# A change to a kernel

A Trainium2 kernel in Tile. Each change is traced through the code before it is run; then its result is given, and at the end why.

## The inputs

From the reference program:

~~~python
D_MODEL = 2048
BATCH = 1
SEQ = 256
DEPTH = 1
GRID_W = 64
GM_GROUPS = 8
GM_HEAD = 128
GM_WIDTH = GM_GROUPS * GM_HEAD
CHUNK = 128
NA_HEADS = 16
NA_HEAD_DIM = 64
NA_WIDTH = NA_HEADS * NA_HEAD_DIM
NA_KR = 8
NA_KC = 16
N_BRANCH = 2
IN_COLS = 2 * GM_WIDTH + 3 * NA_WIDTH + N_BRANCH * D_MODEL
D_FF = 5504
CONV_W = 3
RMS_EPS = 1e-6
LN_EPS = 1e-5
NEG_INF = -1e30
kernel_name = "hybrid_gmlp_natten_convffn_encoder"
_drawn_inputs = setup_inputs
def setup_inputs(seed: int = 0) -> dict:
    key = jax.random.key(seed)
    ks = jax.random.split(key, 17)
    f32 = jnp.float32
    n = lambda k, s: jax.random.normal(k, s, f32)
    return {
        "x": n(ks[0], (BATCH, SEQ, D_MODEL)),
        "norm_mix": 1.0 + 0.1 * n(ks[1], (DEPTH, D_MODEL)),
        "w_in": n(ks[2], (DEPTH, D_MODEL, IN_COLS)) * D_MODEL ** -0.5,
        "gm_ln_g": 1.0 + 0.1 * n(ks[3], (DEPTH, GM_WIDTH)),
        "gm_ln_b": 0.01 * n(ks[4], (DEPTH, GM_WIDTH)),
        "gm_w_s": n(ks[5], (DEPTH, GM_GROUPS, CHUNK, CHUNK)) * CHUNK ** -0.5,
        "gm_b_s": 1.0 + 0.1 * n(ks[6], (DEPTH, GM_GROUPS, CHUNK)),
        "na_rpb": 0.5 * n(ks[7], (DEPTH, NA_HEADS, 2 * NA_KR - 1, 2 * NA_KC - 1)),
        "w_branch": n(ks[8], (DEPTH, GM_WIDTH + NA_WIDTH, D_MODEL)) * GM_WIDTH ** -0.5,
        "w_out": n(ks[9], (DEPTH, D_MODEL, D_MODEL)) * D_MODEL ** -0.5,
        "norm_ffn": 1.0 + 0.1 * n(ks[10], (DEPTH, D_MODEL)),
        "w_up": n(ks[11], (DEPTH, D_MODEL, 2 * D_FF)) * D_MODEL ** -0.5,
        "conv_k": n(ks[12], (DEPTH, CONV_W, 2 * D_FF)) * CONV_W ** -0.5,
        "conv_b": 0.01 * n(ks[13], (DEPTH, 2 * D_FF)),
        "w_down": n(ks[14], (DEPTH, D_FF, D_MODEL)) * D_FF ** -0.5,
        "norm_final": 1.0 + 0.1 * n(ks[15], (D_MODEL,)),
    }
def setup_inputs(seed=0):
    import zlib
    import numpy as np
    out = dict(_drawn_inputs(seed))
    spreads = {}
    factors = {'gm_ln_b': 8.0, 'conv_b': 8.0}
    for name, (base, spread) in spreads.items():
        noise = np.random.default_rng([zlib.crc32(name.encode()), seed]).standard_normal(out[name].shape)
        drawn = base * np.exp(spread * noise) if base else spread * noise
        out[name] = __import__('jax').numpy.asarray(drawn.astype(out[name].dtype))
    for name, factor in factors.items():
        out[name] = (out[name] * factor).astype(out[name].dtype)
    return out
~~~

## The kernel

This version passes the check below. Parts that the changes do not touch are left out, as marked.

~~~python
from contextlib import ExitStack
import concourse.bass as bass
import concourse.tile as tile
from concourse import mybir
from concourse._compat import with_exitstack
from concourse.masks import make_identity
F32 = mybir.dt.float32
F32R = mybir.dt.float32r
AF = mybir.ActivationFunctionType
OP = mybir.AluOpType
AX = mybir.AxisListType
PSUM = bass.MemoryType.PSUM
T = 256
D = 2048
NT = T // 128
KD = D // 128
GMW = 1024
GMG = 8
HEADS = 16
NAW = 1024
DFF = 5504
NF = DFF // 128
IN_COLS = 2 * GMW + 3 * NAW + 2 * D
U0, V0, Q0, K0, VA0, GA0, GB0 = 0, 1024, 2048, 3072, 4096, 5120, 7168
RPB_R, RPB_C = 15, 31
NEG = -1e30
ROWS = T // 64
NBLK = 4
WIN = 32
WIN0 = (0, 8, 24, 32)
UNION = 40
HPG = 4
RUN = (ROWS - 1) * RPB_C + WIN
RMS_EPS = 1e-6
LN_EPS = 1e-5
LOAD_AHEAD = 5
SPLIT_AHEAD = 3
WAKE = 17
V_QUADS, V_ORDER = ((5, 6), (0, 1, 6, 7, 8, 9, 10, 11, 12, 13, 2, 3, 4, 5, 14, 15))
VA_QUADS, VA_ORDER = ((2, 4, 6), (6, 7, 0, 1, 2, 3, 10, 11, 4, 5, 14, 15, 12, 13, 8, 9))
X_TURN = ((0, 0), (3, 1), (1, 2), (4, 2), (5, 3), (2, 4), (6, 6), (7, 9))
SPLIT_TO = (3, 4, 4, 7, 8, 8, 11, 12, 12)
STATS_AT, NORM_AT, LN_AT, LATE_AT, ATTN_AT = ((7, 8, 10, 11, 13, 14, 15, 16), 17, 31, 33, 2)
LOAD_ROWS, LOAD_WS, LOAD_LN, LOAD_LATE = ((8, 11, 14, 17), 30, (24, 26, 28), 20)
GELU_AT = (21, 18)
X_SUMS = ((1, 3, 4), (2, 6, 9), (6, 18, 19))
GATE_PAIRS = (2, 4, 6)
GATE_QUADS = ((2, 4, 6), (1, 3, 5))
GATE_ORDER = (tuple(range(16)), (0, 1, 4, 5, 2, 3, 8, 9, 6, 7, 12, 13, 10, 11, 14, 15))
OUT_PAIRS = (3, 5)
OUT_QUADS = ((3, 5), (1, 3))
OUT_ORDER = (tuple(range(16)), (0, 1, 6, 7, 2, 3, 10, 11, 4, 5, 8, 9, 12, 13, 14, 15))
TURN_X2 = (13, 1)
Y_GAP = 224
DOWN_PAIRS = (3, 5, 7, 9, 10, 12, 14, 16, 17, 19)
DOWN_QUADS = (DOWN_PAIRS, (2, 4, 6, 8, 9, 11, 13, 14, 16, 18))
@with_exitstack
def trunk_kernel(ctx, tc, x, x_t, vecs, w_in, ln_g, ln_b, w_st, b_s, rpb, w_branch, w_out, w_up, w_down,
# ... lines 59 to 61 left out
    def pool(name, side="left", bufs=1, space=None):
        kw = {} if space is None else {"space": space}
        st = ExitStack()
        p = st.enter_context(tc.tile_pool(name=name, bufs=bufs, side=side, reuse_waits="tile", **kw))
        return p, st
    def keep(name, side="left", bufs=1, space=None):
        p, st = pool(name, side, bufs, space)
        ctx.push(st)
        return p
    psum = keep("psum", bufs=8, space=PSUM)
    const = keep("const")
    wpool = keep("weights")
    tmp = keep("tmp")
    hpool = keep("hT")
    ypool, y_st = pool("yT", "right")
    junk = tmp.tile([128, 512], F32, name="junk")
    def bank():
        return psum.tile([128, 512], F32, name="bank")
    pieces = []
    def plan(src, row0, nk, blocks):
        first = len(pieces)
        for k in range(0, nk, 2):
            pieces.append((src, row0 + k * 128, min(2, nk - k), blocks, 128 * src.shape[-1]))
        return first
    def plan_wide(src, row0, order, c0):
        first = len(pieces)
        for k in order:
            pieces.append((src, row0 + k * 128, 2, (c0, 512, 1, 0), 512))
        return first
    raw, split_t = {}, {}
    whole, units = {}, {}
    n_loaded = [0]
    n_split = [0]
    def load_to(n):
        while n_loaded[0] < min(n, len(pieces)):
# ... lines 97 to 102 left out
            w = wpool.tile([128, 2, 512], F32, name="wraw", bufs=LOAD_AHEAD)
# ... lines 104 to 107 left out
            elif nb == 1:
                nc.sync.dma_start(
                    w[:, :kn, :cn],
                    bass.AP(tensor=src.tensor, offset=src.offset + r0 * ld + c0,
                            ap=[[ld, 128], [step, kn], [1, cn]]))
            else:
                for b in range(nb):
                    nc.sync.dma_start(
                        w[:, :kn, b * cn:(b + 1) * cn],
                        bass.AP(tensor=src.tensor, offset=src.offset + r0 * ld + c0 + b * cs,
                                ap=[[ld, 128], [step, kn], [1, cn]]))
            raw[i] = w
            if i in whole:
                whole[i] = w
    def split_to(n):
        while n_split[0] < min(n, len(pieces)):
# ... lines 124 to 127 left out
            h = wpool.tile([128, 2, 512], F32R, name="whi", bufs=SPLIT_AHEAD + 1)
            l = wpool.tile([128, 2, 512], F32R, name="wlo", bufs=SPLIT_AHEAD + 1)
            m = cn * nb
            def part(k):
                nc.scalar.activation(h[:, k, :m], w[:, k, :m], AF.Copy)
                nc.vector.tensor_sub(l[:, k, :m], w[:, k, :m], h[:, k, :m].bitcast(F32))
# ... lines 134 to 147 left out
    def at(i, f):
        tasks.setdefault(i, []).append(f)
    cur = [0]
    def run_tasks(i):
        while tasks.get(i):
            tasks[i].pop(0)()
    def begin(i):
        cur[0] = i
        load_to(i + LOAD_AHEAD)
        if i < len(SPLIT_TO):
            run_tasks(i)
            split_to(SPLIT_TO[i])
        else:
            split_to(i + SPLIT_AHEAD + 1)
            run_tasks(i)
    def natural(src, row0, nk, c0, cn, acts, done):
        n0 = plan(src, row0, nk, (c0, cn, 1, 0))
        return ("nat", n0, nk, cn, acts, done)
    def stationary(src, row0, nk, c0, cn, nb, cs, acts, done):
        n0 = plan(src, row0, nk, (c0, cn, nb, cs))
        return ("ws", n0, nk, cn * nb, acts, done)
    def spread_products(g, ps, i, h, l):
        kind, n0, nk, m, acts, done = g
        k0 = 2 * (i - n0)
        def high(k):
            for b, p in enumerate(ps):
                nc.tensor.matmul(p, h[:, k - k0, b * 128:(b + 1) * 128], acts(k), start=k == 0, stop=k == nk - 1)
        def low(k):
            for b, p in enumerate(ps):
                nc.tensor.matmul(p[:, :T], l[:, k - k0, b * 128:(b + 1) * 128], acts(k)[:, 0, :],
                                 start=False, stop=False)
# ... lines 179 to 188 left out
    def products(g, ps, i, b, h, l):
        kind, n0, nk, m, acts, done = g
        k0 = 2 * (i - n0)
        for kk in range(min(2, nk - k0)):
# ... lines 193 to 199 left out
            nc.tensor.matmul(p, xl, h[:, kk, :m], start=False, stop=False)
            nc.tensor.matmul(p, xh, l[:, kk, :m], start=False, stop=sp)
    lows = []
    def run_group(g, by_block=0):
        kind, n0, nk, m, acts, done = g
        nblk = NT if kind == "nat" else m // 128
        n1 = n0 + (nk + 1) // 2
        ps = None
        for i in range(n0, n1 - by_block):
            begin(i)
            h, l = split_t.pop(i)
# ... lines 211 to 215 left out
            for b in range(nblk):
                products(g, ps, i, b, h, l)
        if not by_block:
            done(ps, n1)
            return
        for b in range(nblk):
            for i in range(n1 - by_block, n1):
                if b == 0:
                    begin(i)
                products(g, ps, i, b, *split_t[i])
            done(ps, b)
    def wide(src, row0, order, c0, acts, quads, room, done, sums=None, odd=None, stored=None, split_room=None):
        n0 = plan_wide(src, row0, order, c0)
        boxes = {}
        for n, q in enumerate(quads):
            i = n0 + 2 * q
            own = odd if odd and n % 2 else split_room or room
            whole[i] = whole[i + 1] = None
            units[i], units[i + 1] = 1, 2
            b = boxes[q] = {}
            if stored:
                b["acts"] = {}
                at(i - 4, lambda b=b, k=order[2 * q]: stored(k // 2, b["acts"]))
            else:
                b["acts"] = sums[order[2 * q]]
            at(i - 3, lambda i=i, b=b: weight_sums(i, b, room))
            at(i - 2, lambda b=b, own=own: weight_sums_split(b, own))
        return ("wide", n0, order, acts, quads, boxes, done)
    def sum_acts_at(i, j, box, pair, room, name, early=False):
        at(i, lambda: act_sums(pair(), box, room, early))
        at(j, lambda: act_sums_split(box, room, name))
    def triple(p, x, h, l, st, sp):
        xh, xl = x
        nc.tensor.matmul(p, xh, h, start=st, stop=False)
        nc.tensor.matmul(p, xl, h, start=False, stop=False)
        nc.tensor.matmul(p, xh, l, start=False, stop=sp)
    def act_blocks(w, a11, a21, a12, a22):
        s3, n1, p2, s4 = (w[:, n * 128:(n + 1) * 128] for n in range(4))
        nc.vector.tensor_sub(s3, a11, a21)
        nc.vector.tensor_sub(n1, a22, a21)
        nc.vector.tensor_add(p2, n1, a11)
        nc.vector.tensor_sub(s4, a12, p2)
    def act_sums(a, box, room, early):
        w = room("f", F32)
        f = w[:, 0].rearrange("p (k t) -> p k t", k=2)
        if early:
            for kk in range(2):
                nc.scalar.activation(f[:, kk], xr[:, 2 * a + kk], AF.Copy, scale=gmix[:, 2 * a + kk:2 * a + kk + 1])
        else:
            nc.vector.tensor_add(f, a[:, :, 0, :].bitcast(F32), a[:, :, 1, :].bitcast(F32))
        act_blocks(w[:, 1], *(f[:, k, t * 128:(t + 1) * 128] for k in range(2) for t in range(2)))
        box["w"] = w
    def act_sums_split(box, room, name):
        w = box.pop("w")
        o = room(name, F32R)
        nc.scalar.activation(o[:, 0], w[:, 1], AF.Copy)
        nc.vector.tensor_sub(o[:, 1], w[:, 1], o[:, 0].bitcast(F32))
        box["s"] = sums_of(o)
    def sums_of(o):
        return [(o[:, 0, n * 128:(n + 1) * 128], o[:, 1, n * 128:(n + 1) * 128]) for n in range(4)]
    def weight_sums(i, box, room):
        r0, r1 = whole.pop(i), whole.pop(i + 1)
        t13, t24 = room("t13", F32), room("t24", F32)
        nc.vector.tensor_add(t13[:, 0], r0[:, 0], r0[:, 1])
        nc.vector.tensor_add(t24[:, 1], t13[:, 0], r1[:, 1])
        nc.vector.tensor_add(t13[:, 1], r0[:, 1], r1[:, 1])
        nc.vector.tensor_add(t24[:, 0], r1[:, 0], t24[:, 1])
        box["w"] = (t13, t24)
    def weight_sums_split(box, room):
        u = []
        for name, t in zip(("13", "24"), box.pop("w")):
            h, l = room("h" + name, F32R), room("l" + name, F32R)
            nc.scalar.activation(h, t, AF.Copy)
            nc.vector.tensor_sub(l, t, h.bitcast(F32))
            u.append((h, l))
        box["t"] = {1: [x[:, 0] for x in u[0]], 3: [x[:, 1] for x in u[0]],
                    2: [x[:, 1] for x in u[1]], 4: [x[:, 0] for x in u[1]]}
    def run_wide(g, tail=0):
        kind, n0, order, acts, quads, boxes, done = g
        n1 = n0 + len(order)
        P = C = None
        def x_of(k, t):
            a = acts(k)
            return a[:, 0, t * 128:(t + 1) * 128], a[:, 1, t * 128:(t + 1) * 128]
        def plain(i, t, c):
            h, l = split_t[i]
            triple(C[t][c], x_of(order[i - n0], t), h[:, c], l[:, c], i == n0, i == n1 - 1)
        for i in range(n0, n1 - tail):
            begin(i)
            q, r = divmod(i - n0, 2)
            if C is None:
                c = [bank() for _ in range(4)]
                C = [c[:2], c[2:]]
            if q not in quads:
                for t, c in ((0, 0), (0, 1), (1, 0), (1, 1)) if i > 1 else ((0, 0), (1, 0), (0, 1), (1, 1)):
                    plain(i, t, c)
                split_t.pop(i)
                continue
            st, sp = q == quads[0], q == quads[-1]
            k, k1 = order[2 * q:2 * q + 2]
            if r == 0:
                if st:
                    P = [bank() for _ in range(4)]
                (h0, l0), (h1, l1) = split_t[i], split_t[i + 1]
                triple(P[0], x_of(k, 0), h0[:, 0], l0[:, 0], st, sp)
                triple(C[0][0], x_of(k1, 0), h1[:, 0], l1[:, 0], False, False)
                triple(C[0][1], boxes[q]["acts"]["s"][3], h1[:, 1], l1[:, 1], False, False)
                split_t.pop(i)
                split_t.pop(i + 1)
                continue
            S, W = boxes[q]["acts"]["s"], boxes[q]["t"]
            triple(P[1], S[1], *W[1], st, sp)
            triple(P[3], S[0], *W[3], st, sp)
            triple(P[2], S[2], *W[2], st, sp)
            triple(C[1][0], x_of(k1, 1), *W[4], False, False)
            if sp:
                done[0](P, i)
        if not tail:
            done[1](C, n1)
            return
        for t in range(NT):
            for c in range(2):
                for i in range(n1 - tail, n1):
                    if t == 0 and c == 0:
                        begin(i)
                    plain(i, t, c)
                done[1](C, t, c)
    def finish_tasks():
        i = cur[0] + 1
        while any(tasks.values()):
            run_tasks(i)
            i += 1
    ident = const.tile([128, 128], F32)
    make_identity(nc, ident)
    xin, xin_st = pool("xin")
    xs = xin.tile([128, NT, D], F32)
    xr = xin.tile([128, KD, T], F32, name="xr")
    def load_x(c0, n):
        nc.sync.dma_start(xs[:, :, c0:c0 + n],
                          bass.AP(tensor=x.tensor, offset=x.offset + c0, ap=[[D, 128], [128 * D, NT], [1, n]]))
    def load_xt(k, n, queue=None):
        (queue or nc.sync).dma_start(xr[:, k:k + n], x_t[:, k:k + n])
    gmix = const.tile([128, KD], F32)
    gffn = const.tile([128, KD], F32)
    ck = const.tile([128, 4, 2 * NF], F32)
    nc.scalar.dma_start(gmix, vecs[:, 0:KD])
    load_xt(1, 1, nc.scalar)
    def load_late():
        nc.sync.dma_start(gffn, vecs[:, KD:2 * KD])
        nc.sync.dma_start(ck.rearrange("p a b -> p (a b)"), vecs[:, 2 * KD:])
    def load_ws():
        nc.sync.dma_start(gm_pool["wsT"], w_st)
    one = const.tile([128, 1], F32)
    nc.vector.memset(one, 1.0)
    def sqrt_ready():
        nc.scalar.activation(one, one, AF.Sqrt)
    sqrt_ready()
    wake = bank()
    def keep_awake(n):
        for _ in range(n):
            nc.tensor.transpose(wake[:, :128], ident, ident)
    keep_awake(WAKE)
    def rstd(name, ssum, n, eps):
        w = ssum.shape[-1]
        a = const.tile([128, w], F32, name=name + "_a")
        r = const.tile([128, w], F32, name=name + "_r")
        s = const.tile([128, w], F32, name=name + "_s")
        nc.vector.tensor_scalar(a, ssum, 1.0 / n, float(eps), op0=OP.mult, op1=OP.add)
        nc.scalar.activation(s, a, AF.Sqrt)
        nc.vector.reciprocal(r, s)
        nc.vector.tensor_mul(s, r, r)
        nc.vector.tensor_mul(s, s, a)
        nc.vector.tensor_scalar(s, s, -0.5, 1.5, op0=OP.mult, op1=OP.add)
        nc.vector.tensor_mul(r, r, s)
        return r
    def bcast_cols(r):
        rb = const.tile([128, T], F32, name="rb")
        p = bank()
        for t in range(NT):
            nc.tensor.matmul(p[:, t * 128:(t + 1) * 128], r[:, t:t + 1].to_broadcast([128, 128]), ident,
                             start=True, stop=True)
        nc.scalar.activation(rb, p[:, :T], AF.Copy)
        return rb
    def split_pair(p, dsts, gs):
        for kk in range(2):
            nc.scalar.activation(dsts[kk][:, 0, :], p[:, kk * T:(kk + 1) * T], AF.Copy,
                                 scale=1.0 if gs is None else gs[:, kk:kk + 1])
        for kk in range(2):
            hi, lo, v = dsts[kk][:, 0, :].bitcast(F32), dsts[kk][:, 1, :], p[:, kk * T:(kk + 1) * T]
            if gs is None:
                nc.vector.tensor_sub(lo, v, hi)
            else:
                nc.vector.scalar_tensor_tensor(lo, v, gs[:, kk:kk + 1], hi, op0=OP.mult, op1=OP.subtract)
    def split_plain(p, dst):
        nc.scalar.activation(dst[:, 0, :], p, AF.Copy)
        nc.vector.tensor_sub(dst[:, 1, :], p, dst[:, 0, :].bitcast(F32))
    def new_pair(p, name):
        t = p.tile([128, 2, 2, T], F32R, name=name)
        pair_of[p, name] = t
        return [t[:, kk] for kk in range(2)]
# ... lines 416 to 418 left out
    x_pairs = [pair_of[hpool, f"h{c}"] for c in range(KD // 2)]
    def x_split(k):
        a, g = xT[k], gmix[:, k:k + 1]
        nc.scalar.activation(a[:, 0, :], xr[:, k], AF.Copy, scale=g)
        nc.vector.scalar_tensor_tensor(a[:, 1, :], xr[:, k], g, a[:, 0, :].bitcast(F32), op0=OP.mult, op1=OP.subtract)
    def x_chunk(c):
        for k in (2 * c, 2 * c + 1):
            x_split(k)
    yT = []
    first_rooms = ("t13", "t24", "h13", "h24", "l13", "l24", "s0", "s1", "s2")
    def first_room(name, dt):
        return ypool.tile([128, 2, 512], dt, name=f"y{first_rooms.index('t13' if name == 'f' else name)}")
    def open_y():
        for k in range(KD // 2):
            yT.extend(new_pair(ypool, f"y{k}"))
        ypool.tile([128, Y_GAP // 4], F32, name="gap")
# ... lines 435 to 437 left out
    def post_sums(P, x, spare):
        p1, p5, p6, p7 = P
        (x11, x12), (x21, x22) = x
        nc.scalar.activation(x11, p1, AF.Copy)
        nc.vector.tensor_sub(spare, x11, p6)
        nc.vector.tensor_add(x12, p5, spare)
        nc.vector.tensor_add(x21, p7, spare)
        nc.vector.tensor_add(x22, p5, x21)
    def add_sums(ps, x):
        for t in range(NT):
            for c in range(2):
                (nc.vector.tensor_sub if c else nc.vector.tensor_add)(x[t][c], ps[t][c], x[t][c])
    def ev_v_sums(P, i):
        def go():
            v = gm_pool["v"] = [gm_pool["p"].tile([128, GMW], F32, name=f"vg{t}") for t in range(NT)]
            gm_pool["v4"] = [[v[t][:, c * 512:(c + 1) * 512] for c in range(2)] for t in range(NT)]
            post_sums(P, gm_pool["v4"], junk)
        at(i + 1, go)
    def ev_v(ps, i):
        add_sums(ps, gm_pool["v4"])
        su = gm_pool["sum"] = const.tile([128, NT], F32, name="vsum")
        def gelu(t):
            v = gm_pool["v"][t]
            nc.scalar.activation(v, v, AF.Gelu_apprx_tanh, scale=st1["r"][:, t:t + 1], accum_out=su[:, t:t + 1])
        for t in range(NT):
            at(GELU_AT[t], lambda t=t: gelu(t))
        at(LN_AT, ln_stats)
    def ln_stats():
        i = cur[0]
        nm = const.tile([128, NT], F32, name="nmu")
        s2 = const.tile([128, NT], F32, name="vs2")
        s4 = const.tile([128, NT, 2], F32, name="vs4")
        nr = const.tile([128, NT], F32, name="nmr")
        su = gm_pool["sum"]
        nc.vector.tensor_scalar(nm, su, -1.0 / GMW, None, op0=OP.mult)
        box = {}
        def squares(t):
            for c in range(2):
                nc.scalar.activation(junk, gm_pool["v"][t][:, c * 512:(c + 1) * 512], AF.Square,
                                     bias=nm[:, t:t + 1], accum_out=s4[:, t, c:c + 1])
        def scale():
            nc.vector.tensor_add(s2, s4[:, :, 0], s4[:, :, 1])
            box["r"] = rstd("ln", s2, GMW, LN_EPS)
            nc.vector.tensor_mul(nr, nm, box["r"])
        def normal(t):
            v = gm_pool["v"][t]
            nc.scalar.activation(v, v, AF.Identity, scale=box["r"][:, t:t + 1], bias=nr[:, t:t + 1])
        def affine(t):
            v = gm_pool["v"][t]
            nc.vector.tensor_mul(v, v, gm_pool["g"])
            nc.vector.tensor_add(v, v, gm_pool["b"])
# ... lines 489 to 494 left out
    def ev_u(j):
        def done(ps, i):
            G = gm_pool["p"]
            if j == 0:
                gm_pool["u"] = [G.tile([128, T], F32, name=f"u{b}") for b in range(8)]
# ... lines 500 to 502 left out
            def act():
                for b in range(4):
                    nc.scalar.activation(gm_pool["u"][j * 4 + b], us[b], AF.Gelu_apprx_tanh)
# ... lines 506 to 509 left out
    def combine(ps):
        outs = []
        bs = []
        for p in ps:
            t = tmp.tile([128, T], F32, name="tb", bufs=3)
            nc.scalar.activation(t, p[:, T:], AF.Copy)
            a = tmp.tile([128, T], F32, name="ta", bufs=6)
            nc.vector.tensor_add(a, p[:, :T], t)
            outs.append(a)
        return outs
    def mix(g):
        p = bank()
        for t in range(NT):
            nc.tensor.matmul(p[:, t * 128:(t + 1) * 128], gm_pool["v"][t][:, g * 128:(g + 1) * 128],
                             gm_pool["wsT"][:, g, :], start=True, stop=True)
        y = gm_pool["p"].tile([128, T], F32, name="ya", bufs=1)
        for t in range(NT):
            nc.vector.tensor_add(y[:, t * 128:(t + 1) * 128], p[:, t * 128:(t + 1) * 128], gm_pool["bs"][:, g, :])
        nc.vector.tensor_mul(y, y, gm_pool["u"][g])
        split_plain(y, yT[g])
    at_pool = {}
    def ev_va_sums(P, i):
        def go():
            va = at_pool["va"] = [first_room(n, F32) for n in ("t13", "t24")]
            at_pool["va4"] = [[v[:, c] for c in range(2)] for v in va]
            post_sums(P, at_pool["va4"], junk)
        at(i + 1, go)
# ... lines 537 to 539 left out
        def scale():
            for t in range(NT):
                nc.scalar.activation(va[t], va[t], AF.Copy, scale=st1["r"][:, t:t + 1])
        def windows(r):
            for b in range(NBLK):
                c0 = (r % 2) * 64 + WIN0[b]
                nc.gpsimd.dma_start(at_pool["v"][r * WIN:(r + 1) * WIN, b, :],
                                    va[r // 2][c0:c0 + WIN].rearrange("p a b -> p (a b)"))
# ... lines 548 to 551 left out
    def in_blocks(t):
        return t.rearrange("p (r b c) -> p b c r", r=ROWS, b=NBLK)[:, :, ::-1, ::-1]
    def packed(t):
        return t.rearrange("p (b c r) -> p b c r", b=NBLK, r=ROWS)
    def ev_qk(j):
        def done(ps, i):
            a = combine(ps)
            rows_of = (slice(0, 64), slice(64, 128))
            def spread(b):
                A = at_pool["p"]
                q, k, hp = a[b], a[2 + b], 2 * j + b
                KL = at_pool["kl"]
                nc.vector.tensor_mul(q, q, st1["rb"])
                nc.vector.tensor_mul(k, k, st1["rb"])
                Q, K = [], []
                for s in range(2):
                    own, oth = rows_of[s], rows_of[1 - s]
                    qs = A.tile([128, T], F32R, name=f"qs{s}")
                    ks = A.tile([128, T], F32R, name=f"ks{s}")
# ... lines 571 to 582 left out
    def bias_start(i, g):
        A = at_pool["p"]
        runs = []
        def load(b, r):
            t, half = divmod(b, 2)
            if b % 2 == 0 and r == 0:
                runs.append(A.tile([128, HPG, 128], F32, name=f"run{t}"))
            nc.gpsimd.dma_start(
                runs[t][half * 64 + r:half * 64 + 64:ROWS, :, :RUN],
                bass.AP(tensor=rpb.tensor,
                        offset=rpb.offset + (g * HPG * RPB_R + ROWS + r) * RPB_C + WIN0[b] - 16 * b,
                        ap=[[1, 16], [RPB_R * RPB_C, HPG], [1, RUN]]))
# ... lines 595 to 603 left out
            def select(dst, src, n, side):
                sign, base, k0, k1 = side
                nc.gpsimd.affine_select(out=dst[:, :, k0:k1], in_=src[:, :, k0:k1] if src is dst else src,
                                        pattern=[[0, n], [4 * sign, k1 - k0]], compare_op=OP.is_ge, fill=NEG,
                                        base=base + 4 * sign * k0, channel_multiplier=sign)
# ... lines 609 to 615 left out
        def mask(t):
            if t == 0:
                at_pool["bias", g] = A.tile([128, NT, HPG, 128], F32, name="bias")
            for b in (2 * t, 2 * t + 1):
                keep_window(b)
# ... lines 621 to 624 left out
    def attend(hp, i):
        A = at_pool["p"]
        box = {}
        def scores():
            Q, K, KL = at_pool.pop(("qk", hp))
# ... lines 630 to 637 left out
            sc = A.tile([128, 2, NT, 128], F32, name="sc", bufs=2)
# ... lines 639 to 647 left out
            mx = const.tile([128, 2, NT], F32, name="mx", bufs=2)
            sm = const.tile([128, 2, NT], F32, name="sm", bufs=2)
# ... lines 650 to 653 left out
        def soft():
            sc, mx, sm = box["p"], box["mx"], box["sm"]
            for s in range(2):
                for t in range(NT):
                    nc.scalar.activation(sc[:, s, t, :], sc[:, s, t, :], AF.Exp, bias=mx[:, s, t:t + 1],
                                         accum_out=sm[:, s, t:t + 1])
            nc.vector.reciprocal(sm, sm)
        def weigh():
            sc, sm = box["p"], box["sm"]
            for s in range(2):
                for t in range(NT):
                    nc.vector.tensor_scalar(sc[:, s, t, :], sc[:, s, t, :], sm[:, s, t:t + 1], None, op0=OP.mult)
        def turn():
            sc = box["p"]
            pT = A.tile([128, 2, NT, 128], F32, name="pT", bufs=1)
            pp = bank()
            for s in range(2):
                for t in range(NT):
                    c = (s * NT + t) * 128
                    nc.tensor.transpose(pp[:, c:c + 128], sc[:, s, t, :], ident)
            nc.scalar.activation(pT.rearrange("p a b c -> p (a b c)"), pp, AF.Copy)
            box["pT"] = pT
        def apply():
            pT = box["pT"]
            pp = bank()
            for b in range(NBLK):
# ... lines 680 to 694 left out
    def gate_tile(br):
        mg["t", br] = mg["p"].tile([128, NT, 1024], F32, name=f"g{br}")
    def ev_gate(br, j):
        def done(ps, i):
            if j == 0:
                gate_tile(br)
            g = mg[br, j] = mg["t", br][:, :, j * 512:(j + 1) * 512]
            for t in range(NT):
                nc.scalar.activation(g[:, t, :], ps[t], AF.Sigmoid, scale=st1["r"][:, t:t + 1])
        return done
    def ev_gate_sums(br):
        def done(P, i):
            def go():
                gate_tile(br)
                mg["x", br] = [[mg["t", br][:, t, c * 512:(c + 1) * 512] for c in range(2)] for t in range(NT)]
                post_sums(P, mg["x", br], junk)
            at(i + 1, go)
        return done
    def ev_gate_wide(br):
        def done(ps, i):
            g = mg["t", br]
            add_sums(ps, mg["x", br])
            def sigmoid():
                for t in range(NT):
                    nc.scalar.activation(g[:, t, :], g[:, t, :], AF.Sigmoid, scale=st1["r"][:, t:t + 1])
            at(i + 1, sigmoid)
            for c in range(2):
                mg[br, 2 + c] = g[:, :, c * 512:(c + 1) * 512]
        return done
    def ev_branch(br, j):
        def done(ps, i):
            g = mg[br, j]
            for t in range(NT):
                nc.vector.tensor_mul(g[:, t, :], ps[t], g[:, t, :])
            if br == 1:
                for t in range(NT):
                    nc.vector.tensor_add(g[:, t, :], g[:, t, :], mg[0, j][:, t, :])
                at(i + 2, lambda: turn_m(j))
        return done
    def open_m(half):
        p, mg["m_st", half] = pool(f"mT{half}")
        for c in range(half * 4, half * 4 + 4):
            mg["mT"] += new_pair(p, f"m{c}")
            mg["pairs"].append(pair_of[p, f"m{c}"])
    mg["mT"], mg["pairs"] = [], []
    def turn_m(j):
        if j == 2:
            open_m(1)
        g = mg[1, j]
        for k2 in range(2):
            p = bank()
            for kk in range(2):
                c = k2 * 2 + kk
                for t in range(NT):
                    nc.tensor.transpose(p[:, kk * T + t * 128:kk * T + (t + 1) * 128],
                                        g[:, t, c * 128:(c + 1) * 128], ident)
            k = j * 4 + k2 * 2
            split_pair(p, mg["mT"][k:k + 2], None)
    rs = {}
    def ev_sums(j, room):
        def done(P, i):
            x2 = rs["x2"]
            p1, p5, p6, p7 = P
            x11, x12, x21, x22 = (x2[:, t, c * 512:(c + 1) * 512] for t in range(2) for c in (j, j + 1))
            m = {}
            def first_half():
                ab, cd = room("t13", F32), room("t24", F32)
                m["v"], m["u3"], m["w"] = cd[:, 0], cd[:, 1], ab[:, 0]
                nc.scalar.activation(ab[:, 0], p1, AF.Copy)
                nc.vector.tensor_add(x11, p1, x11)
                nc.vector.tensor_sub(ab[:, 1], ab[:, 0], p6)
                nc.vector.tensor_add(m["v"], p5, ab[:, 1])
                nc.vector.tensor_add(m["u3"], p7, ab[:, 1])
                nc.vector.tensor_add(m["w"], p5, m["u3"])
            def second_half():
                nc.vector.tensor_sub(x12, x12, m["v"])
                nc.vector.tensor_add(x21, x21, m["u3"])
                nc.vector.tensor_sub(x22, x22, m["w"])
            at(i + 1, first_half)
            at(i + 2, second_half)
        return done
    def load_residual(j):
        nc.gpsimd.dma_start(rs["x2"][:, :, j * 512:(j + 1) * 512],
                            bass.AP(tensor=x.tensor, offset=x.offset + j * 512,
                                    ap=[[D, 128], [128 * D, NT], [1, 512]]))
    def ev_out(g):
        def done(ps, i):
            x2 = rs["x2"]
            for t in range(NT):
                for c in range(2):
                    v = x2[:, t, (2 * g + c) * 512:(2 * g + c + 1) * 512]
                    nc.vector.tensor_add(v, ps[t][c], v)
            def squares(j):
                for t in range(NT):
                    nc.scalar.activation(junk, x2[:, t, j * 512:(j + 1) * 512], AF.Square,
                                         accum_out=rs["ss"][:, t, j:j + 1])
            for c in range(2):
                at(i + TURN_X2[g] + c, lambda j=2 * g + c: turn_x2(j))
                at(i + 3 + c, lambda j=2 * g + c: squares(j))
            if g == 1:
                at(i + 5, norm2)
        return done
    def norm2():
        s = const.tile([128, NT], F32, name="ss2")
        nc.vector.tensor_reduce(s, rs["ss"], axis=AX.X, op=OP.add)
        r = rstd("n2", s, D, RMS_EPS)
        at(cur[0] + 3, lambda: rs.__setitem__("rb", bcast_cols(r)))
    def turn_x2(j):
        x2 = rs["x2"]
        for k2 in range(2):
            p = bank()
            for kk in range(2):
                c = j * 4 + k2 * 2 + kk
                for t in range(NT):
                    nc.tensor.transpose(p[:, kk * T + t * 128:kk * T + (t + 1) * 128],
                                        x2[:, t, c * 128:(c + 1) * 128], ident)
            k = j * 4 + k2 * 2
            rs["h", k], rs["h", k + 1] = new_pair(hpool, f"h{k // 2}")
            split_pair(p, (rs["h", k], rs["h", k + 1]), gffn[:, k:k + 2])
    ff = {}
    def ev_up(f0, nb):
        def done(ps, i):
# ... lines 817 to 819 left out
            for p in ps:
                t = tmp.tile([128, T], F32, name="tb", bufs=3)
                nc.scalar.activation(t, p[:, T:], AF.Copy)
                u = tmp.tile([128, T], F32, name="ta", bufs=6)
                nc.vector.tensor_add(u, p[:, :T], t)
                a.append(u)
            def conv(b):
                c = []
                for u, ch in ((a[b], f0 + b), (a[n + b], NF + f0 + b)):
                    nc.vector.tensor_mul(u, u, rs["rb"])
                    v = ff["p"].tile([128, T], F32, name="tc", bufs=4)
# ... lines 831 to 838 left out
            def gate(b, g, v):
                nc.scalar.activation(g, g, AF.Silu)
                nc.vector.tensor_mul(g, g, v)
                at(cur[0] + 1, lambda: split_plain(g, ff["a"][f0 + b]))
                own[b] = g
                if b and f0 // 2 in ff["kept"]:
                    at(cur[0] + 2, sums)
                    at(cur[0] + 3, sums_split)
            def sums():
                own["w"] = ff["more"].tile([128, 512], F32, name="sw")
                act_blocks(own["w"], *(own[k][:, t * 128:(t + 1) * 128] for k in range(2) for t in range(2)))
            def sums_split():
                o = ff["more"].tile([128, 2, 512], F32R, name="so")
                split_plain(own["w"], o)
                nc.gpsimd.dma_start(ff["kept"][f0 // 2], o.bitcast(F32))
# ... lines 854 to 858 left out
    def add_down(p, t, j):
        x2 = rs["x2"]
        c = slice(j * 512, (j + 1) * 512)
        nc.vector.tensor_add(x2[:, t, c], p, x2[:, t, c])
    def square_columns(t, j):
        nc.scalar.activation(junk, rs["x2"][:, t, j * 512:(j + 1) * 512], AF.Square,
                             accum_out=fin["ss"][:, t, j:j + 1])
    def scale_columns(t, j):
        c = rs["x2"][:, t, j * 512:(j + 1) * 512]
        nc.vector.tensor_mul(c, c, fin["g", j])
# ... lines 869 to 872 left out
        def squares(j):
            for t in range(NT):
                square_columns(t, j)
        def columns(j):
            for t in range(NT):
                scale_columns(t, j)
            at(cur[0] + 3, fin["load"])
# ... lines 880 to 882 left out
    def finish_start():
        fin["part"] = const.tile([128, NT], F32, name="part")
        nc.vector.tensor_reduce(fin["part"], fin["ss"][:, :, 0:2], axis=AX.X, op=OP.add)
        nc.vector.tensor_scalar(fin["part"], fin["part"], 1.0 / D, RMS_EPS, op0=OP.mult, op1=OP.add)
    def finish(ps, t, c):
        x2 = rs["x2"]
        add_down(ps[t][c], t, 2 + c)
        square_columns(t, 2 + c)
        if c == 0:
            fin["y", t] = hpool.tile([128, 2, 512], F32, name=f"h{t}")
# ... lines 893 to 898 left out
        a, r, q, e, pt, both = (const.tile([128, 1], F32, name=f"{n}3{t}") for n in "arqepb")
        nc.vector.tensor_scalar(pt, fin["ss"][:, t, 2:3], 1.0 / D, fin["part"][:, t:t + 1], op0=OP.mult, op1=OP.add)
        nc.vector.tensor_scalar(a, fin["ss"][:, t, 3:4], 1.0 / D, pt, op0=OP.mult, op1=OP.add)
        nc.scalar.activation(q, a, AF.Sqrt)
        nc.vector.reciprocal(r, q)
        nc.vector.scalar_tensor_tensor(e, r, r, a, op0=OP.mult, op1=OP.mult)
        nc.vector.tensor_scalar(e, e, -0.5, 1.5, op0=OP.mult, op1=OP.add)
        def write():
            on_act = (3,) if t else (1, 3)
            cuts = (0, 256, 768, 1024, 1536, 2048)
            for n in (0, 1, 2, 3, 4):
                v = x2[:, t, cuts[n]:cuts[n + 1]]
                u = y[:, n - 3] if n > 2 else v
                if n in on_act:
                    nc.scalar.activation(v, u, AF.Copy, scale=both)
                else:
                    nc.vector.tensor_scalar(v, u, r, e, op0=OP.mult, op1=OP.mult)
                if n == 0:
                    nc.vector.tensor_mul(both, r, e)
            for n in (0, 1, 2, 3, 4):
                (nc.scalar if n == 3 else nc.sync).dma_start(out[0, t * 128:(t + 1) * 128, cuts[n]:cuts[n + 1]],
                                                             x2[:, t, cuts[n]:cuts[n + 1]])
        if t:
            write()
        else:
            fin["out"] = write
    w_in2 = w_in[0]
# ... lines 926 to 928 left out
    def sums_room(name, dt):
        return s_room["p"].tile([128, 2, 512], dt, name=name)
    def odd_room(name, dt):
        return s_room["odd"].tile([128, 2, 512], dt, name=name)
    first_sums = {2 * q: {} for q, _, _ in X_SUMS}
    g_v = wide(w_in2, 0, V_ORDER, V0, xt, V_QUADS, first_room, (ev_v_sums, ev_v), first_sums,
               odd_room)
    g_va = wide(w_in2, 0, VA_ORDER, VA0, xt, VA_QUADS, first_room, (ev_va_sums, ev_va), first_sums)
    for n, (q, i, j) in enumerate(X_SUMS):
        sum_acts_at(i, j, first_sums[2 * q], lambda q=q: q,
                    lambda name, dt, i=i: first_room("s2" if name == "f" and i < 9 else name, dt), f"s{n}", True)
    g_u = [stationary(w_in2, 0, KD, U0 + j * 512, 512, 1, 0, xt, ev_u(j)) for j in range(2)]
    def g_qk(j):
        return stationary(w_in2, 0, KD, Q0 + j * 256, 256, 2, K0 - Q0, xt, ev_qk(j))
    def g_gate(br, j):
        return natural(w_in2, 0, KD, (GA0, GB0)[br] + j * 512, 512, xt, ev_gate(br, j))
    def g_branch(br, j):
        return natural(w_br, br * 1024, 8, j * 512, 512, lambda k: yT[br * 8 + k], ev_branch(br, j))
    g_at = [g_qk(0), g_gate(0, 0), g_qk(1), g_gate(1, 0), g_qk(2), g_gate(0, 1), g_qk(3), g_gate(1, 1),
            g_branch(0, 0), g_branch(0, 1)]
    g_m = [g_branch(1, 0), g_branch(1, 1)]
    x_sums, m_sums = ({2 * q: {} for q in qs} for qs in (GATE_PAIRS, OUT_PAIRS))
    g_gw = [wide(w_in2, 0, GATE_ORDER[br], (GA0, GB0)[br] + 1024, xt, GATE_QUADS[br], sums_room,
                 (ev_gate_sums(br), ev_gate_wide(br)), x_sums) for br in range(2)]
    g_m2 = [g_branch(br, j) for j in (2, 3) for br in range(2)]
    g_o = [wide(w_o, 0, OUT_ORDER[g], g * 1024, lambda k: mg["mT"][k], OUT_QUADS[g], sums_room,
                (ev_sums(2 * g, sums_room), ev_out(g)), m_sums) for g in range(2)]
    for n, q in enumerate(GATE_PAIRS):
        i = g_gw[0][1] - 3 + 3 * n
        sum_acts_at(i, i + 1, x_sums[2 * q], lambda q=q: x_pairs[q], sums_room, f"s{n}")
    for n, q in enumerate(OUT_PAIRS):
        i = g_o[0][1] + 3 + 3 * n
        sum_acts_at(i, i + 1, m_sums[2 * q], lambda q=q: mg["pairs"][q], sums_room, f"s{n}")
    g_up = []
    for f in range(0, NF, 2):
        nb = min(2, NF - f)
        g_up.append(stationary(w_u, 0, KD, f * 128, nb * 128, 2, DFF, lambda k: rs["h", k], ev_up(f, nb)))
    h_room = {n: f"h{i}" for i, n in enumerate(("t13", "t24", "h13", "h24", "l13", "l24", "s0", "s1"))}
    def down_room(name, dt):
        return hpool.tile([128, 2, 512], dt, name=h_room[name])
    def both_rooms(name, dt):
        n = ff[name] = ff.get(name, -1) + 1
        return (ff["twice"] if n % 2 else hpool).tile([128, 2, 512], dt, name=h_room[name])
    def stored(pair, box):
        n = ff["turn"] = ff.get("turn", -1) + 1
        o = down_room(f"s{n % 2}", F32R)
        nc.gpsimd.dma_start(o.bitcast(F32), ff["kept"][pair])
        box["s"] = sums_of(o)
    def down_order(g):
        free = [p for p in range(NF // 2) if p not in DOWN_PAIRS]
        kept = list(DOWN_PAIRS)
        pairs = [(kept if q in DOWN_QUADS[g] else free).pop(0) for q in range(NF // 2)]
        return tuple(2 * p + kk for p in pairs for kk in range(2)) + (NF - 1,)
    g_dn = [wide(w_d, 0, down_order(g), g * 1024, lambda k: ff["a"][k], DOWN_QUADS[g], down_room,
                 (ev_sums(2 * g, down_room), ev_down if g == 0 else finish), stored=stored, split_room=both_rooms) for g in range(2)]
    dram = keep("dram", space=bass.MemoryType.DRAM)
    ff["kept"] = {p: dram.tile([128, 2, 512], F32, name=f"sums{p}") for p in DOWN_PAIRS}
    preload[0] = [lambda: load_xt(0, 1)]
    for n, (c, _) in enumerate(X_TURN[1:]):
        preload[n + 2] = [lambda c=c: load_xt(2 * c, 2)]
    for n, i in enumerate(LOAD_ROWS):
        preload.setdefault(i, []).append(lambda n=n: load_x(512 * n, 512))
    at(0, lambda: x_split(0))
    at(0, lambda: split_to(1))
    for c, i in X_TURN[1:]:
        at(i, lambda c=c: x_chunk(c))
    xsq = const.tile([128, NT, 4], F32)
    def x_stats(c, t):
        nc.scalar.activation(junk, xs[:, t, c * 512:(c + 1) * 512], AF.Square, accum_out=xsq[:, t, c:c + 1])
    def x_norm():
        s = const.tile([128, NT], F32, name="ss1")
        nc.vector.tensor_reduce(s, xsq, axis=AX.X, op=OP.add)
        r = rstd("n1", s, D, RMS_EPS)
        st1["r"] = r
    for n, i in enumerate(STATS_AT):
        at(i, lambda n=n: x_stats(*divmod(n, 2)))
    at(NORM_AT, x_norm)
# ... lines 1006 to 1008 left out
    gm_pool["wsT"] = G.tile([128, GMG, 128], F32, name="wsT")
    gm_pool["g"] = G.tile([128, GMW], F32, name="lng")
    gm_pool["b"] = G.tile([128, GMW], F32, name="lnb")
    gm_pool["bs"] = G.tile([128, GMG, 128], F32, name="bsb")
    preload[LOAD_WS] = [load_ws]
    for n, (dst, src) in enumerate(((gm_pool["g"], ln_g), (gm_pool["b"], ln_b),
                                    (gm_pool["bs"].rearrange("p a b -> p (a b)"), b_s))):
        preload[LOAD_LN[n]] = [lambda dst=dst, src=src: nc.sync.dma_start(
            dst, bass.AP(tensor=src.tensor, offset=src.offset, ap=[[0, 128], [1, GMW]]))]
    preload.setdefault(LOAD_LATE, []).append(load_late)
    def open_attn():
        xin_st.close()
        A, at_pool["st"] = pool("attn")
        at_pool["p"] = A
        at_pool["kl"] = [A.tile([128, T], F32R, name=f"kl{s}") for s in range(2)]
        for s in range(2):
            nc.gpsimd.memset(at_pool["kl"][s][(1 - s) * 64:(2 - s) * 64].bitcast(F32), 0.0)
        at_pool["v"] = A.tile([128, NBLK, NAW], F32, name="vw")
        bias_start(g_u[1][1] + 2, 0)
# ... lines 1028 to 1044 left out
    for g in g_m[1:]:
        run_group(g)
    for g in g_gw:
        run_wide(g)
    s_st.close()
    for g in g_m2:
        run_group(g)
    rs["ss"] = const.tile([128, NT, 4], F32, name="ss_2")
    def open_x2():
        mg_st.close()
        y_st.close()
        xp, xp_st = pool("x2", "right")
        ctx.push(xp_st)
        rs["x2"] = xp.tile([128, NT, D], F32, name="x2")
        s_room["p"], s_room["st"] = pool("sums")
        for j in range(4):
            load_residual(j)
# ... lines 1062 to 1069 left out
    ff["ap"] = [fa.tile([128, min(2, NF - k), 2, T], F32R, name=f"a{k // 2}") for k in range(0, NF, 2)]
# ... lines 1071 to 1073 left out
    def open_conv():
        ff["p"], fc["st"] = pool("conv", "right")
# ... lines 1076 to 1078 left out
    def open_twice():
        more_st.close()
        ff["twice"], twice_st = pool("twice")
        ctx.push(twice_st)
    at(g_dn[0][1] + 3, open_twice)
    def open_fin():
        fc["st"].close()
        fin["p"], fin_st = pool("fin", "right")
        ctx.push(fin_st)
        for _ in range(2):
            load_fin()
    fin["ss"] = const.tile([128, NT, 4], F32, name="ss_3")
    at(g_dn[0][1] + 6, open_fin)
    def load_fin():
        j = fin["next"] = fin.get("next", -1) + 1
        fin["g", j] = fin["p"].tile([128, 512], F32, name="gfin", bufs=2)
        nc.gpsimd.dma_start(fin["g", j], bass.AP(tensor=norm_final.tensor, offset=norm_final.offset + j * 512,
                                                 ap=[[0, 128], [1, 512]]))
# ... lines 1097 to 1102 left out
_INS = ['x', 'x_t', 'vecs', 'w_in', 'gm_ln_g', 'gm_ln_b', 'w_st', 'gm_b_s', 'na_rpb', 'w_branch', 'w_out', 'w_up',
        'w_down', 'norm_final']
_OUTS = [((1, 256, 2048), 'float32')]
def kernel(**inputs):
# ... lines 1107 to 1113 left out
    def columns(name):
        return _np.asarray(inputs[name]).reshape(-1, 128).T
# ... lines 1116 to 1119 left out
    for name in _INS:
        a = _np.ascontiguousarray(laid[name])
        arrays[f"in_{name}_dram"] = a
        args.append(nc.dram_tensor(f"in_{name}_dram", a.shape, _mybir.dt.from_np(a.dtype), kind="ExternalInput").ap())
    for i, (shape, dtype) in enumerate(_OUTS):
        dt = _mybir.dt.from_np(_np.dtype(dtype))
        args.append(nc.dram_tensor(f"out_{i}_dram", shape, dt, kind="ExternalOutput").ap())
# ... lines 1127 to 1132 left out
~~~

## The check

Each version is built for the chip and then run in the instruction-level simulator with its race detector on. The run must end, and the outputs must be finite and agree with the reference within bounds. A version can fail by a data race, a semaphore race, a deadlock, NaN or inf, wrong values, a read of memory that it has not written, or a refusal by the build. The simulator fills memory that was never written with NaN and refuses most reads of bytes that still belong to an earlier tile. Tile gives a tile its slot at its first write; tiles of one tag take their slots in the order in which the code first writes them, while other ready work may be reordered; a deadlock over slots is found when the kernel is built. The race detector takes semaphore waits and drains, with what follows from them, as order. Queue order serves between TensorE's matmuls and transposes, except in the row-tile case below; on another engine it does not order a compute instruction's write after an earlier compute instruction's read, whatever the distance. It also counts as data races, when nothing orders them, two engines on one PSUM bank and 32-partition quadrant, reads included; two matmuls from different row tiles of one tiling mode into one bank and quadrant; and two Pool instructions in which different Q7 cores both read or both write the same 16 partitions, the cores being counted from each operand's start partition. A wait on an engine's compute instruction covers its earlier compute instructions. Most reads of SBUF or PSUM bytes last written under another tensor's name are refused, padding included.

## Change 1, to the kernel above

~~~diff
--- before.py
+++ after.py
@@ -44,9 +44,10 @@
 LOAD_ROWS, LOAD_WS, LOAD_LN, LOAD_LATE = ((8, 11, 14, 17), 30, (24, 26, 28), 20)
 GELU_AT = (21, 18)
 X_SUMS = ((1, 3, 4), (2, 6, 9), (6, 18, 19))
-GATE_PAIRS = (2, 4, 6)
-GATE_QUADS = ((2, 4, 6), (1, 3, 5))
-GATE_ORDER = (tuple(range(16)), (0, 1, 4, 5, 2, 3, 8, 9, 6, 7, 12, 13, 10, 11, 14, 15))
+GATE_KEPT, GATE_MADE = (1, 2, 6), 4
+GATE_QUADS = ((0, 2, 4, 6), (2, 4, 6))
+GATE_ORDER = ((2, 3, 0, 1, 4, 5, 6, 7, 12, 13, 10, 11, 8, 9, 14, 15), (0, 1, 6, 7, 2, 3, 10, 11, 4, 5, 14, 15, 12, 13, 8, 9))
+KEEP_AT = (22, 25, 29)
 OUT_PAIRS = (3, 5)
 OUT_QUADS = ((3, 5), (1, 3))
 OUT_ORDER = (tuple(range(16)), (0, 1, 6, 7, 2, 3, 10, 11, 4, 5, 8, 9, 12, 13, 14, 15))
@@ -270,7 +271,7 @@
         o = room(name, F32R)
         nc.scalar.activation(o[:, 0], w[:, 1], AF.Copy)
         nc.vector.tensor_sub(o[:, 1], w[:, 1], o[:, 0].bitcast(F32))
-        box["s"] = sums_of(o)
+        box["s"], box["tile"] = sums_of(o), o
     def sums_of(o):
         return [(o[:, 0, n * 128:(n + 1) * 128], o[:, 1, n * 128:(n + 1) * 128]) for n in range(4)]
     def weight_sums(i, box, room):
@@ -294,12 +295,17 @@
         kind, n0, order, acts, quads, boxes, done = g
         n1 = n0 + len(order)
         P = C = None
+        begun = set()
+        def first(t, c):
+            new = (t, c) not in begun
+            begun.add((t, c))
+            return new
         def x_of(k, t):
             a = acts(k)
             return a[:, 0, t * 128:(t + 1) * 128], a[:, 1, t * 128:(t + 1) * 128]
         def plain(i, t, c):
             h, l = split_t[i]
-            triple(C[t][c], x_of(order[i - n0], t), h[:, c], l[:, c], i == n0, i == n1 - 1)
+            triple(C[t][c], x_of(order[i - n0], t), h[:, c], l[:, c], first(t, c), i == n1 - 1)
         for i in range(n0, n1 - tail):
             begin(i)
             q, r = divmod(i - n0, 2)
@@ -318,8 +324,8 @@
                     P = [bank() for _ in range(4)]
                 (h0, l0), (h1, l1) = split_t[i], split_t[i + 1]
                 triple(P[0], x_of(k, 0), h0[:, 0], l0[:, 0], st, sp)
-                triple(C[0][0], x_of(k1, 0), h1[:, 0], l1[:, 0], False, False)
-                triple(C[0][1], boxes[q]["acts"]["s"][3], h1[:, 1], l1[:, 1], False, False)
+                triple(C[0][0], x_of(k1, 0), h1[:, 0], l1[:, 0], first(0, 0), False)
+                triple(C[0][1], boxes[q]["acts"]["s"][3], h1[:, 1], l1[:, 1], first(0, 1), False)
                 split_t.pop(i)
                 split_t.pop(i + 1)
                 continue
@@ -327,7 +333,7 @@
             triple(P[1], S[1], *W[1], st, sp)
             triple(P[3], S[0], *W[3], st, sp)
             triple(P[2], S[2], *W[2], st, sp)
-            triple(C[1][0], x_of(k1, 1), *W[4], False, False)
+            triple(C[1][0], x_of(k1, 1), *W[4], first(1, 0), False)
             if sp:
                 done[0](P, i)
         if not tail:
@@ -729,7 +735,7 @@
             if br == 1:
                 for t in range(NT):
                     nc.vector.tensor_add(g[:, t, :], g[:, t, :], mg[0, j][:, t, :])
-                at(i + 2, lambda: turn_m(j))
+                at(g_gw[1][1] + 2 if j == 1 else i + 2, lambda: turn_m(j))
         return done
     def open_m(half):
         p, mg["m_st", half] = pool(f"mT{half}")
@@ -947,15 +953,24 @@
     g_at = [g_qk(0), g_gate(0, 0), g_qk(1), g_gate(1, 0), g_qk(2), g_gate(0, 1), g_qk(3), g_gate(1, 1),
             g_branch(0, 0), g_branch(0, 1)]
     g_m = [g_branch(1, 0), g_branch(1, 1)]
-    x_sums, m_sums = ({2 * q: {} for q in qs} for qs in (GATE_PAIRS, OUT_PAIRS))
+    x_sums, m_sums = ({2 * q: {} for q in qs} for qs in (GATE_KEPT + (GATE_MADE,), OUT_PAIRS))
     g_gw = [wide(w_in2, 0, GATE_ORDER[br], (GA0, GB0)[br] + 1024, xt, GATE_QUADS[br], sums_room,
                  (ev_gate_sums(br), ev_gate_wide(br)), x_sums) for br in range(2)]
     g_m2 = [g_branch(br, j) for j in (2, 3) for br in range(2)]
     g_o = [wide(w_o, 0, OUT_ORDER[g], g * 1024, lambda k: mg["mT"][k], OUT_QUADS[g], sums_room,
                 (ev_sums(2 * g, sums_room), ev_out(g)), m_sums) for g in range(2)]
-    for n, q in enumerate(GATE_PAIRS):
-        i = g_gw[0][1] - 3 + 3 * n
-        sum_acts_at(i, i + 1, x_sums[2 * q], lambda q=q: x_pairs[q], sums_room, f"s{n}")
+    dram = keep("dram", space=bass.MemoryType.DRAM)
+    x_kept = {q: dram.tile([128, 2, 512], F32, name=f"xsums{q}") for q in GATE_KEPT}
+    def keep_sums(q):
+        nc.gpsimd.dma_start(x_kept[q], first_sums[2 * q]["tile"].bitcast(F32))
+    def kept_sums(n, q):
+        o = sums_room(f"s{n}", F32R)
+        nc.gpsimd.dma_start(o.bitcast(F32), x_kept[q])
+        x_sums[2 * q]["s"] = sums_of(o)
+    for n, q in enumerate(GATE_KEPT):
+        at(KEEP_AT[n], lambda q=q: keep_sums(q))
+        at(g_gw[0][1] - 4 + n, lambda n=n, q=q: kept_sums(n, q))
+    sum_acts_at(g_gw[0][1] - 1, g_gw[0][1] + 1, x_sums[2 * GATE_MADE], lambda: x_pairs[GATE_MADE], sums_room, "s3")
     for n, q in enumerate(OUT_PAIRS):
         i = g_o[0][1] + 3 + 3 * n
         sum_acts_at(i, i + 1, m_sums[2 * q], lambda q=q: mg["pairs"][q], sums_room, f"s{n}")
@@ -981,7 +996,6 @@
         return tuple(2 * p + kk for p in pairs for kk in range(2)) + (NF - 1,)
     g_dn = [wide(w_d, 0, down_order(g), g * 1024, lambda k: ff["a"][k], DOWN_QUADS[g], down_room,
                  (ev_sums(2 * g, down_room), ev_down if g == 0 else finish), stored=stored, split_room=both_rooms) for g in range(2)]
-    dram = keep("dram", space=bass.MemoryType.DRAM)
     ff["kept"] = {p: dram.tile([128, 2, 512], F32, name=f"sums{p}") for p in DOWN_PAIRS}
     preload[0] = [lambda: load_xt(0, 1)]
     for n, (c, _) in enumerate(X_TURN[1:]):
~~~

### Trace

1. The diff in order.
 - Constants: GATE_PAIRS goes; GATE_KEPT (1, 2, 6), GATE_MADE 4, new GATE_QUADS and GATE_ORDER, KEEP_AT (22, 25, 29).
 - `act_sums_split`: the box also keeps the tile.
 - `run_wide`: `first(t, c)` sets the start flag of each C bank.
 - `ev_branch`: `turn_m(1)` moves to `g_gw[1][1] + 2`.
 - Sums: three pair sums go through new DRAM tiles `xsums1/2/6`, written by `keep_sums` and read into tags `s0..s2` by `kept_sums`; pair 4 is made under a new tag `s3`.
 - The `dram` pool opens earlier in the planning code.

2. Piece numbers. `plan_wide` adds one piece per entry of the order, so g_v is 0..15 and g_va 16..31. Each g_u has 8 pieces: 32..47. Eight groups of 8 in g_at give 48..111, two branches of 4 give 112..119, g_m is 120..123 and 124..127. Then g_gw is 128..143 and 144..159, and g_m2 starts at 160.

3. Do orders and keys match? Order 0 is 2,3,0,1,4,5,6,7,12,13,10,11,8,9,14,15: every k once. Quads 0,2,4,6 start at order[0,4,8,12] = 2,4,12,8, which are pairs 1,2,6,4. Order 1 also has every k once; quads 2,4,6 start at 2,4,12. `x_sums` has keys 2,4,12,8. `first_sums` has 2,4,12, so `first_sums[2 * q]` exists for all kept pairs. No KeyError follows.

4. Are the kept tiles still those tiles at 22, 25, 29? X_SUMS splits them at 4, 9 and 19 into `s0, s1, s2`, which are tags y6, y7, y8. The printed users of `first_room` otherwise take y0..y5, except the early "f" in y8 at 1 and 2. The y6 and y7 tags are next written by `split_plain(y, yT[g])` in `mix`, which needs `gm_pool["u"]` from pieces 32 on. The DMA read is traced earlier, so the later yT tile waits for that reader's release. `box["tile"]` is set before each keep. g_va reads the same sums at 21, 25 and 29, and reads do not clash.

5. Are the values right for the gates? The kept sums come from `xr` times `gmix`, and `xT` is the same product split in two. The gates use `xt` and scale by `st1["r"]` afterwards, as does V. The s-blocks depend only on the pair, not on the weights. The values carry over.

6. DRAM trip: `nc.gpsimd.dma_start(x_kept[q], first_sums[2 * q]["tile"].bitcast(F32))` fills all 128 x 2 x 512, and `kept_sums` reads the same tile at 124, 125, 126. A second DMA on one queue is not ordered behind the first; the Trainium skill's page on DMA requires a wait on the first's completion semaphore. These are Tile tiles with a traced write and read, so that wait is generated. No cast occurs, since both sides are F32 views. The names differ from `sums{p}`, and no bytes are shared. Moving `dram` crosses no opening of an SBUF pool in the printed lines.

7. Is `s_room["p"]` open at 124, earlier than the old first use at 125? The opening is in left-out lines. However, `s_st.close()` uses a plain local, and piece 124 begins in `for g in g_m[1:]: run_group(g)`, after those lines. The printed structure points to an opening before that loop; the exact line is unseen.

8. Quad 0 prefetch. `weight_sums` for i = 128 is at 125, and `begin(125)` runs `load_to(130)`, after which pieces 128 and 129 are in `whole`. `weight_sums_split` is at 126. At `begin(128)`, `split_to(132)` has covered 129, so `split_t[i + 1]` exists. Reuse of t13/h13 by quad 2 (sums 129, split 130) follows the quad 0 matmuls of 129 in program order, the usual spacing of four pieces.

9. Start flags. At 128: P[0] starts, C00 and C01 get `first` True. At 129: P1, P3, P2 start, C10 gets True. C11 is first touched by `plain` at 130, with True; the other three get False there. The last pieces, 142 and 143, are plain, so stop falls at n1 - 1. Each tile is a whole bank of 512 fp32, so one start cannot clear another group's bits. For groups whose first quad is plain, all four `first` calls are True at n0 only, as before. In the tail of g_dn the flags have already been taken.

10. Do eight banks suffice? From 128 P and C hold all eight until `post_sums` at 142. The ps of g_m[1] are read in `done(ps, n1)` before 128. `turn_m(0)` is at 126 and its banks are released by `split_pair`. The old `turn_m(1)` at 130 would have asked for a bank while C11 and all P were live; it is now at 146. There C of group 1 holds four, P of group 1 comes only at 148, and two banks pass through. The closing line is `at(g_gw[1][1] + 2 if j == 1 else i + 2, ...)`.

11. Does the delay break g1's slot? `mg[1, 1]` is a view of the first g1 tile. The second g1 tile is first written by `post_sums` at 158, since quad 6 ends at 157. The read at 146 comes first. The second g0 tile at 142 replaces nothing `turn_m(1)` reads. The wide group sets keys 2 and 3 only. m2 and m3 are in mT0, and their first consumers are g_m2's successors. `g_gw` is defined when the closure runs.

12. Pair 4: `act_sums` at 127 reads h4 hi and lo, the split at 129 writes `s3`, used at 140. Tag f now has one user.

13. Space: `s3` adds 4096 bytes. Live in the gate phase: weights 53248, tmp 11264, h 32768, y 37088, g0 and g1 16384, mT0 16384, sums 11 x 4096 = 45056; total 212192 plus a few KiB of const. That is past 212992 with const. Does the limit lie there? The passing down phase holds 53248 + 11264 + 32768 + x2 16384 + a 88064 + twice 16384 + fin 4096 = 222208 plus the same const. The build accepts that, so the actual limit lies above the new gate phase by about 10 KB. The suspicion closes.

14. Engine neighbours: the added Pool work is only DMA triggers, so no pair of Pool compute instructions arises. The removed act_sums for pairs 1, 2, 6 at 125..132 took only their own tiles' waits along. F32R tiles filled through a bitcast DMA and then used by matmul also occur in `stored`, with the same view and operand.

15. Weighing: no wrong key, flag, bank or slot was found. The riskiest new access is eight live banks from 128 on, closed by the move of `turn_m(1)` to 146; next comes the use of the sums pool at 124, whose opening is unseen but precedes the printed loop. The forecast is a pass.

Verdict before the run: it passes the check (chance of passing: 83 in 100).

### Result

The version passed the check. It also gave the right result on a Trainium2 chip.

## Why change 1 passed

A near version deadlocked:

~~~text
DeadlockException: Deadlock detected!
Tile g1_4688 (needed by I-4689, InstActivation from kernel.py::442) is waiting for a slot of tag 'g1' (without tag= or offset=, a tile's tag is its name) of pool 'merge' (bufs=1); all of that tag's slots are held by g1_2553.
Tile wraw_4785 (needed by I-4786, InstDMACopy from kernel.py::110) is waiting for a slot of tag 'wraw' (without tag= or offset=, a tile's tag is its name) of pool 'weights' (bufs=5); all of that tag's slots are held by wraw_4682, wraw_4706, wraw_4724, wraw_4742, wraw_4765.
If the tiles on a line above must be live at the same time, raise bufs= for their tag or give some of them another tag.
[cut]
~~~

From that version to this one (the hunks that bear on the fault; 5 others are left out):

~~~diff
--- before.py
+++ after.py
@@ -731,5 +736,5 @@
                 for t in range(NT):
                     nc.vector.tensor_add(g[:, t, :], g[:, t, :], mg[0, j][:, t, :])
-                at(g_m2[0][1] + 3 if j == 1 else i + 2, lambda: turn_m(j))
+                at(g_gw[1][1] + 2 if j == 1 else i + 2, lambda: turn_m(j))
         return done
     def open_m(half):
~~~

Moving `turn_m(1)` is the place where this change could most easily have broken. It reads `mg[1, 1]`, a view of the first `g1` tile. `gate_tile(1)` makes a second `g1` tile, and its tag has one slot.

In the passing version the read stands at `g_gw[1][1] + 2`, piece 146. The second `g1` tile is first written by `post_sums`. Quad 6 of group 1 ends at 157, so that write comes at 158. The old tile has had its last reader traced twelve pieces earlier, and its slot can be released.

The near version had `at(g_m2[0][1] + 3 if j == 1 else i + 2, ...)`, piece 163. That puts the last read after the whole second wide group, which ends at 159. The message then says `g1_4688`, needed by an InstActivation, waits while the slot is held by `g1_2553`. The activation is likely `nc.scalar.activation(x11, p1, AF.Copy)`. The waiting `wraw` load is likely the jam behind it: the stalled `post_sums` keeps its banks and the later pieces cannot advance to 163. The message is cut, so that part of the cycle is not shown.

The deciding rule is the message's: a tag with `bufs=1` gives the next tile a slot only after the earlier one lets go.

The trace in hindsight. The forecast was right; step 11 decided it, with 146 against 158. Step 15 ranked the banks and then the sums pool, and did not name that slot, which is where the near version failed.

Step 4: "early "f" in y8 at 1 and 2" is false; X_SUMS gives 3 and 6 (1 and 2 are the pairs). "The y6 and y7 tags are next written by `split_plain(y, yT[g])` in `mix`" is false too: `open_y` puts two entries of `yT` in each tag, and `mix` has the eight groups of GMG, so it writes `yT[0]` to `yT[7]`, which are y0 to y3. Tags y6 and y7 hold `yT[12]` to `yT[15]`, which belong to the attention branch and are written in left-out lines. The conclusion stands, because that writer also comes later than the keeps.

Step 8: that the reuse "follows the quad 0 matmuls of 129" holds for the split at 130 only. The sums at 129 run inside `begin(129)`, before those matmuls; this is harmless, because no matmul reads t13 or t24.

Step 10: "From 128 P and C hold all eight" is false. At 128 only P[0], C00 and C01 are written; C11 comes at 130. "while C11 and all P were live" is false too: `run_tasks(130)` precedes C11's first write, so seven were live. Step 15 repeats the "eight live banks from 128 on".

Step 14: "removed act_sums for pairs 1, 2, 6" is false; the removed GATE_PAIRS were 2, 4, 6.

Step 7 rested on left-out lines; the pass settles that the sums pool is open at 124. It also settles the space doubt of step 13.

To carry over. When a delayed task reads a tile of a one-slot tag, compare its new piece number with the piece at which the next tile of that tag is first written; where the read waits for that write or for work behind it, the read has to come first.
